# Early operand copies and a split accumulation start for the branch-B projection, with prefetched branch-A and residual inputs around the merge phase

A Trainium2 kernel in Tile, reviewed for correctness before it was run.

## The reference

~~~python
import math, functools
import jax, jax.numpy as jnp
from jax import lax
import numpy as np
D_MODEL = 1024
BATCH = 1
SEQ = 512
DEPTH = 1
DEC_BATCH = 1
DEC_SEQ = 64
PAST_LEN = 256
CHUNK = 64
N_META = 16
Q_BLOCK = 128
EPS = 1e-6
NEG_INF = -1e30
A_HEADS = 8
A_HEAD_DIM = 64
A_V_DIM = 2 * A_HEAD_DIM
A_QK_WIDTH = A_HEADS * 2 * A_HEAD_DIM
A_V_WIDTH = A_HEADS * A_V_DIM
A_SCALE = A_HEAD_DIM ** -0.5
N_BUCKETS = 32
MAX_DISTANCE = 128
B_HEADS = 8
B_HEAD_DIM = 128
B_WIDTH = B_HEADS * B_HEAD_DIM
B_SCALE = B_HEAD_DIM ** -0.5
CONV_WIDTH = 4
GDN_BLOCK = 64
D_FF = 4 * D_MODEL
OFF_KA = A_QK_WIDTH
OFF_VA = OFF_KA + A_QK_WIDTH
OFF_B = OFF_VA + A_V_WIDTH
OFF_Z = OFF_B + 3 * B_WIDTH
OFF_BETA = OFF_Z + B_WIDTH
OFF_ALPHA = OFF_BETA + B_HEADS
OFF_GA = OFF_ALPHA + B_HEADS
OFF_GB = OFF_GA + D_MODEL
N_IN = OFF_GB + D_MODEL
SPLITS = (OFF_KA, OFF_VA, OFF_B, OFF_Z, OFF_BETA, OFF_ALPHA, OFF_GA, OFF_GB)
kernel_name = "hybrid_diffattn_gdn_stream_step"
def _rmsnorm(x, w):
    xf = x.astype(jnp.float32)
    y = xf * lax.rsqrt(jnp.mean(xf * xf, axis=-1, keepdims=True) + EPS)
    return (y * w.astype(jnp.float32)).astype(x.dtype)
def _l2norm(x):
    xf = x.astype(jnp.float32)
    return xf * lax.rsqrt(jnp.sum(xf * xf, axis=-1, keepdims=True) + EPS)
def _lambda_init(layer):
    return 0.8 - 0.6 * math.exp(-0.3 * layer)
def _rel_bias(q_pos, k_pos, table):
    rel = k_pos[None, :] - q_pos[:, None]
    half = N_BUCKETS // 2
    exact = half // 2
    n = jnp.abs(rel)
    large = exact + (jnp.log(jnp.maximum(n, 1).astype(jnp.float32) / exact)
                     / math.log(MAX_DISTANCE / exact) * (half - exact)).astype(jnp.int32)
    large = jnp.minimum(large, half - 1)
    bucket = jnp.where(rel > 0, half, 0) + jnp.where(n < exact, n, large)
    return jnp.transpose(jnp.take(table, bucket, axis=0).astype(jnp.float32), (2, 0, 1))
def _diff_core(q, k, v, bias, mask, lam):
    s = jnp.einsum("bqhmd,bkhmd->bmhqk", q, k).astype(jnp.float32) * A_SCALE + bias
    if mask is not None:
        s = jnp.where(mask, s, NEG_INF)
    p = jax.nn.softmax(s, axis=-1)
    w = p[:, 0] - lam * p[:, 1]
    return jnp.einsum("bhqk,bkhe->bqhe", w.astype(v.dtype), v)
def _key_end(last_tok, total):
    if last_tok < N_META:
        return N_META
    c = (last_tok - N_META) // CHUNK + 1
    return min(total, N_META + c * CHUNK)
def _prompt_attend(q, k, v, lam, rel_table):
    total = q.shape[1]
    pos = jnp.arange(total)
    cid = jnp.where(pos < N_META, 0, 1 + (pos - N_META) // CHUNK)
    outs = []
    for s in range(0, total, Q_BLOCK):
        e = min(s + Q_BLOCK, total)
        kend = _key_end(e - 1, total)
        bias = _rel_bias(pos[s:e], pos[:kend], rel_table)
        mask = cid[s:e, None] >= cid[None, :kend]
        outs.append(_diff_core(q[:, s:e], k[:, :kend], v[:, :kend], bias, mask, lam))
    return jnp.concatenate(outs, axis=1)
def _sample_attend(q, k, v, lam, rel_table, k_past, v_past):
    bsz, past = k_past.shape[0], k_past.shape[1]
    t = q.shape[1]
    k_all = jnp.concatenate([k_past.reshape(bsz, past, A_HEADS, 2, A_HEAD_DIM).astype(k.dtype), k], axis=1)
    v_all = jnp.concatenate([v_past.astype(v.dtype), v], axis=1)
    pos_k = jnp.arange(past + t)
    bias = _rel_bias(pos_k[past:], pos_k, rel_table)
    return _diff_core(q, k_all, v_all, bias, None, lam)
def _causal_conv(x, w):
    return lax.conv_general_dilated(x, w[:, None, :].astype(x.dtype), window_strides=(1,), padding="VALID",
                                    dimension_numbers=("NWC", "WIO", "NWC"),
                                    feature_group_count=x.shape[-1])
def _gated_delta(q, k, v, g, beta, s0):
    bsz, t = q.shape[0], q.shape[1]
    c = GDN_BLOCK
    n = -(-t // c)
    pad = n * c - t
    def prep(a):
        a = jnp.pad(a, [(0, 0), (0, pad)] + [(0, 0)] * (a.ndim - 2))
        a = a.reshape((bsz, n, c) + a.shape[2:])
        return jnp.moveaxis(a, [1, 2], [0, 3])
    q, k, v, g, beta = prep(q), prep(k), prep(v), prep(g), prep(beta)
    g = jnp.cumsum(g, axis=-1)
    tri_incl = jnp.tril(jnp.ones((c, c), dtype=bool))
    tri_strict = jnp.tril(jnp.ones((c, c), dtype=bool), -1)
    decay = jnp.exp(jnp.where(tri_incl, g[..., :, None] - g[..., None, :], -jnp.inf))
    kb = k * beta[..., None]
    lmat = jnp.where(tri_strict, jnp.einsum("...id,...jd->...ij", kb, k) * decay, 0.0)
    amat = lmat + jnp.eye(c, dtype=lmat.dtype)
    u = lax.linalg.triangular_solve(amat, v * beta[..., None], left_side=True, lower=True, unit_diagonal=True)
    w = lax.linalg.triangular_solve(amat, kb * jnp.exp(g)[..., None], left_side=True, lower=True,
                                    unit_diagonal=True)
    def step(s, xs):
        qc, kc, uc, wc, gc, dc = xs
        v_new = uc - jnp.einsum("bhcd,bhde->bhce", wc, s)
        intra = jnp.einsum("bhid,bhjd->bhij", qc, kc) * dc
        o = jnp.einsum("bhcd,bhde->bhce", qc * jnp.exp(gc)[..., None], s) + jnp.einsum("bhij,bhje->bhie", intra, v_new)
        glast = gc[..., -1]
        s = s * jnp.exp(glast)[..., None, None] + jnp.einsum(
            "bhcd,bhce->bhde", kc * jnp.exp(glast[..., None] - gc)[..., None], v_new)
        return s, o
    s_fin, o = lax.scan(step, s0, (q, k, u, w, g, decay))
    o = jnp.moveaxis(o, [0, 3], [1, 2])
    o = o.reshape((bsz, n * c) + o.shape[3:])[:, :t]
    return o, s_fin
def _layer(x, attend, conv_past, ssm0, lam_init, p):
    f32 = jnp.float32
    bsz, t, _ = x.shape
    h = _rmsnorm(x, p["norm1"])
    proj = h @ p["w_in"]
    qa, ka, va, qkv_b, z_b, beta_b, alpha_b, gate_a, gate_b = jnp.split(proj, SPLITS, axis=-1)
    qa = _rmsnorm(qa.reshape(bsz, t, A_HEADS, 2, A_HEAD_DIM), p["q_norm"])
    ka = _rmsnorm(ka.reshape(bsz, t, A_HEADS, 2, A_HEAD_DIM), p["k_norm"])
    va = va.reshape(bsz, t, A_HEADS, A_V_DIM)
    lam = (jnp.exp(jnp.sum(p["lambda_q1"].astype(f32) * p["lambda_k1"].astype(f32)))
           - jnp.exp(jnp.sum(p["lambda_q2"].astype(f32) * p["lambda_k2"].astype(f32))) + lam_init)
    o_a = attend(qa, ka, va, lam)
    o_a = (_rmsnorm(o_a, p["sub_norm"]) * (1.0 - lam_init)).reshape(bsz, t, A_V_WIDTH)
    conv_in = jnp.concatenate([conv_past.astype(qkv_b.dtype), qkv_b], axis=1)
    new_conv = conv_in[:, conv_in.shape[1] - (CONV_WIDTH - 1):]
    qkv = jax.nn.silu(_causal_conv(conv_in, p["conv_w"]).astype(f32)).reshape(bsz, t, 3, B_HEADS, B_HEAD_DIM)
    qb = _l2norm(qkv[:, :, 0]) * B_SCALE
    kb = _l2norm(qkv[:, :, 1])
    vb = qkv[:, :, 2]
    beta = jax.nn.sigmoid(beta_b.astype(f32))
    g = -jnp.exp(p["A_log"].astype(f32)) * jax.nn.softplus(alpha_b.astype(f32) + p["dt_bias"].astype(f32))
    o_b, s_new = _gated_delta(qb, kb, vb, g, beta, ssm0.astype(f32))
    z = jax.nn.silu(z_b.astype(f32)).reshape(bsz, t, B_HEADS, B_HEAD_DIM)
    o_b = (_rmsnorm(o_b, p["gdn_norm"]) * z).reshape(bsz, t, B_WIDTH).astype(x.dtype)
    y_a = o_a @ p["w_br_a"]
    y_b = o_b @ p["w_br_b"]
    mix = jax.nn.sigmoid(gate_a + p["b_gate"][0]) * y_a + jax.nn.sigmoid(gate_b + p["b_gate"][1]) * y_b
    x = x + mix @ p["w_out"]
    h2 = _rmsnorm(x, p["norm2"])
    x = x + jnp.square(jax.nn.relu(h2 @ p["w_up"])) @ p["w_down"]
    k_rows = ka.reshape(bsz, t, A_HEADS, 2 * A_HEAD_DIM)
    return x, k_rows, va, s_new.astype(ssm0.dtype), new_conv
def setup_inputs(seed: int = 0) -> dict:
    key = jax.random.key(seed)
    ks = jax.random.split(key, 32)
    f32 = jnp.float32
    def nrm(k, shape, scale):
        return jax.random.normal(k, shape, f32) * scale
    dt = jnp.exp(jax.random.uniform(ks[20], (DEPTH, B_HEADS), f32, math.log(1e-3), math.log(1e-1)))
    return {
        "x_prompt": nrm(ks[0], (BATCH, SEQ, D_MODEL), 1.0),
        "x_sample": nrm(ks[1], (DEC_BATCH, DEC_SEQ, D_MODEL), 1.0),
        "cache_attn_k": nrm(ks[2], (DEPTH, DEC_BATCH, PAST_LEN, A_HEADS, 2 * A_HEAD_DIM), 1.0),
        "cache_attn_v": nrm(ks[3], (DEPTH, DEC_BATCH, PAST_LEN, A_HEADS, A_V_DIM), 1.0),
        "state_gdn": nrm(ks[4], (DEPTH, DEC_BATCH, B_HEADS, B_HEAD_DIM, B_HEAD_DIM), 0.05),
        "state_conv": nrm(ks[5], (DEPTH, DEC_BATCH, CONV_WIDTH - 1, 3 * B_WIDTH), 1.0),
        "meta_tokens": nrm(ks[6], (N_META, D_MODEL), 1.0),
        "rel_bias": nrm(ks[7], (N_BUCKETS, A_HEADS), 0.1),
        "norm1": 1.0 + nrm(ks[8], (DEPTH, D_MODEL), 0.02),
        "w_in": nrm(ks[9], (DEPTH, D_MODEL, N_IN), D_MODEL ** -0.5),
        "b_gate": nrm(ks[10], (DEPTH, 2, D_MODEL), 0.02),
        "q_norm": 1.0 + nrm(ks[11], (DEPTH, A_HEAD_DIM), 0.02),
        "k_norm": 1.0 + nrm(ks[12], (DEPTH, A_HEAD_DIM), 0.02),
        "lambda_q1": nrm(ks[13], (DEPTH, A_HEAD_DIM), 0.1),
        "lambda_k1": nrm(ks[14], (DEPTH, A_HEAD_DIM), 0.1),
        "lambda_q2": nrm(ks[15], (DEPTH, A_HEAD_DIM), 0.1),
        "lambda_k2": nrm(ks[16], (DEPTH, A_HEAD_DIM), 0.1),
        "sub_norm": 1.0 + nrm(ks[17], (DEPTH, A_V_DIM), 0.02),
        "conv_w": nrm(ks[18], (DEPTH, CONV_WIDTH, 3 * B_WIDTH), CONV_WIDTH ** -0.5),
        "A_log": jnp.log(jax.random.uniform(ks[19], (DEPTH, B_HEADS), f32, 1.0, 16.0)),
        "dt_bias": dt + jnp.log(-jnp.expm1(-dt)),
        "gdn_norm": 1.0 + nrm(ks[21], (DEPTH, B_HEAD_DIM), 0.02),
        "w_br_a": nrm(ks[22], (DEPTH, A_V_WIDTH, D_MODEL), A_V_WIDTH ** -0.5),
        "w_br_b": nrm(ks[23], (DEPTH, B_WIDTH, D_MODEL), B_WIDTH ** -0.5),
        "w_out": nrm(ks[24], (DEPTH, D_MODEL, D_MODEL), D_MODEL ** -0.5),
        "norm2": 1.0 + nrm(ks[25], (DEPTH, D_MODEL), 0.02),
        "w_up": nrm(ks[26], (DEPTH, D_MODEL, D_FF), D_MODEL ** -0.5),
        "w_down": nrm(ks[27], (DEPTH, D_FF, D_MODEL), D_FF ** -0.5),
    }
def reference(x_prompt, x_sample, cache_attn_k, cache_attn_v, state_gdn, state_conv, meta_tokens, rel_bias,
              norm1, w_in, b_gate, q_norm, k_norm, lambda_q1, lambda_k1, lambda_q2, lambda_k2, sub_norm,
              conv_w, A_log, dt_bias, gdn_norm, w_br_a, w_br_b, w_out, norm2, w_up, w_down):
    bp = x_prompt.shape[0]
    bs = x_sample.shape[0]
    xp = jnp.concatenate([jnp.broadcast_to(meta_tokens[None].astype(x_prompt.dtype), (bp, N_META, D_MODEL)),
                          x_prompt], axis=1)
    xs = x_sample
    kp_l, vp_l, sp_l, cp_l, ks_l, vs_l, ss_l, cs_l = [], [], [], [], [], [], [], []
    for l in range(DEPTH):
        p = {"norm1": norm1[l], "w_in": w_in[l], "b_gate": b_gate[l], "q_norm": q_norm[l], "k_norm": k_norm[l],
             "lambda_q1": lambda_q1[l], "lambda_k1": lambda_k1[l], "lambda_q2": lambda_q2[l],
             "lambda_k2": lambda_k2[l], "sub_norm": sub_norm[l], "conv_w": conv_w[l], "A_log": A_log[l],
             "dt_bias": dt_bias[l], "gdn_norm": gdn_norm[l], "w_br_a": w_br_a[l], "w_br_b": w_br_b[l],
             "w_out": w_out[l], "norm2": norm2[l], "w_up": w_up[l], "w_down": w_down[l]}
        lam_init = _lambda_init(l)
        xp, kp, vp, sp, cp = _layer(
            xp, functools.partial(_prompt_attend, rel_table=rel_bias),
            jnp.zeros((bp, CONV_WIDTH - 1, 3 * B_WIDTH), state_conv.dtype),
            jnp.zeros((bp, B_HEADS, B_HEAD_DIM, B_HEAD_DIM), state_gdn.dtype), lam_init, p)
        xs, ks_, vs_, ss, cs = _layer(
            xs, functools.partial(_sample_attend, rel_table=rel_bias, k_past=cache_attn_k[l], v_past=cache_attn_v[l]),
            state_conv[l], state_gdn[l], lam_init, p)
        kp_l.append(kp); vp_l.append(vp); sp_l.append(sp); cp_l.append(cp)
        ks_l.append(ks_); vs_l.append(vs_); ss_l.append(ss); cs_l.append(cs)
    y_prompt = xp[:, N_META:]
    y_sample = xs
    return (y_prompt, y_sample, jnp.stack(kp_l), jnp.stack(vp_l), jnp.stack(sp_l), jnp.stack(cp_l),
            jnp.stack(ks_l), jnp.stack(vs_l), jnp.stack(ss_l), jnp.stack(cs_l))
_drawn_inputs = setup_inputs
def setup_inputs(seed=0):
    import zlib
    import numpy as np
    out = dict(_drawn_inputs(seed))
    spreads = {}
    factors = {'b_gate': 8.0,
     'q_norm': 6.68,
     'k_norm': 3.103,
     'lambda_k1': 3.682,
     'lambda_k2': 3.315,
     'sub_norm': 87.524,
     'gdn_norm': 118.691,
     'norm2': 11.666,
     'cache_attn_k': 8.0,
     'cache_attn_v': 8.0,
     'rel_bias': 3.217}
    for name, (base, spread) in spreads.items():
        noise = np.random.default_rng([zlib.crc32(name.encode()), seed]).standard_normal(out[name].shape)
        drawn = base * np.exp(spread * noise) if base else spread * noise
        out[name] = __import__('jax').numpy.asarray(drawn.astype(out[name].dtype))
    for name, factor in factors.items():
        out[name] = (out[name] * factor).astype(out[name].dtype)
    return out
~~~

## The kernel before

This version passed the check below.

Parts that the change does not touch are left out, as marked.

~~~python
from collections import deque
from contextlib import ExitStack
import concourse.bass as bass
import concourse.tile as tile
from concourse import mybir
from concourse._compat import with_exitstack
F32 = mybir.dt.float32
F32R = mybir.dt.float32r
I32 = mybir.dt.int32
AF = mybir.ActivationFunctionType
ALU = mybir.AluOpType
AX = mybir.AxisListType
PSUM = bass.MemoryType.PSUM
DRAM = bass.MemoryType.DRAM
P = 128
KC = 8
D = 1024
T = 592
TP = 528
H = 8
TILES = [(0, 80), (80, 128), (208, 128), (336, 128), (464, 128)]
NT = 5
SPLIT = 336
HALVES = ((0, SPLIT), (SPLIT, T))
N0, TQ = 16, 576
QHALVES = ((0, 288), (288, 576))
TH = TQ // 2
QTILES = [(0, 128), (128, 128), (256, 128), (384, 128), (512, 64)]
OFF_QA, OFF_KA, OFF_VA, OFF_B, OFF_Z, OFF_BA, OFF_GA, OFF_GB = 0, 1024, 2048, 3072, 6144, 7168, 7184, 8208
EPS = 1e-6
A_SCALE = 64 ** -0.5
B_SCALE = 128 ** -0.5
LAM0 = 0.2
NB = 32
BVW = 720
NEG = -1e30
PG = 3
QUANTUM = 8
AHEAD, BACKLOG, BANK = -400, 6000, 0
SC = 3
WT = 2
HELD = 3
MASKED = -32768.0
THR = [0, 1, 2, 3, 4, 5, 6, 7, 8, 12, 16, 23, 32, 46, 64, 91]
class Pace:
    FIX = {"PE": 20, "DVE": 65, "ACT": 180, "POOL": 110, "SP": 450, "SW": 1000}
# ... lines 47 to 53 left out
    def region(x):
# ... lines 55 to 60 left out
        return x.tensor.name, (p, p + n0, f, f + n)
    def free(self, x):
        return max([u[2] for u in self.uses.get(self.region(x[:])[0], [])], default=0.0)
    def store(self, queue, dst, src):
        k, r = self.region(src)
        self.stores.append((self.after(k, r, "", False), (k, self.region(dst)[0]), lambda: queue.dma_start(dst, src)))
    def flush(self, now=1e30, key=None):
        go = [s for s in self.stores if key in s[1] or key is None and s[0] <= now]
        self.stores = [s for s in self.stores if s not in go]
        for s in go:
            s[2]()
    def fresh(self, x, t):
        self.uses[self.region(x[:])[0]] = [((0, P, 0, 1 << 30), "", t, True)]
    def after(self, key, r, eng, write):
        t = 0.0
        for q, e, end, w in self.uses.get(key, ()):
# ... lines 77 to 143 left out
class Tags:
# ... lines 145 to 149 left out
    def tile(self, shape, dtype, name, tag):
        n = self.bufs.get(tag, 1)
        x = self.pl.tile(shape, dtype, name=name, tag=tag, bufs=n)
# ... lines 153 to 159 left out
class Task:
    def __init__(self, nm, src, c0, body, need=None, seven=False):
        self.nm, self.src, self.c0, self.body = nm, src, c0, body
        self.need = need or (lambda: True)
# ... lines 164 to 175 left out
):
    nc = tc.nc
    pace = Pace()
    V, S, G, TE, Q = (Engine(pace, e, n) for e, n in ((nc.vector, "DVE"), (nc.scalar, "ACT"), (nc.gpsimd, "POOL"),
                                                      (nc.tensor, "PE"), (nc.sync, "SP")))
    ctx.enter_context(tc.manual_schedule())
    def pool(name, side="left", **kw):
        return tc.tile_pool(name=name, bufs=1, side=side, reuse_waits="tile", **kw)
    dp = ctx.enter_context(tc.tile_pool(name="dram", bufs=1, space=DRAM))
    pg = Tags(pace, ctx.enter_context(tc.tile_pool(name="pg", bufs=1, space=PSUM)), pg=PG)
    pt = Tags(pace, ctx.enter_context(tc.tile_pool(name="pt", bufs=1, space=PSUM)), pt=8 - PG)
# ... lines 187 to 192 left out
    def bank(name):
        return pt.tile([P, 512], F32, name=name, tag="pt")
# ... lines 195 to 197 left out
    def small(pl, n, tag):
        small_n[0] += 1
        return pl.tile([P, n], F32, name=f"{tag}{small_n[0]}", tag=tag)
# ... lines 201 to 208 left out
    def rsqrt_steps(v_, y_, t_):
# ... lines 210 to 216 left out
        V.scalar_tensor_tensor(y_, t_, 1.5 * k, y_, ALU.add, ALU.mult)
    def split(hi, lo, src):
        S.copy(hi, src)
        V.tensor_tensor(lo, src, hi.bitcast(F32), ALU.subtract)
# ... lines 221 to 231 left out
    def stream(tasks):
# ... lines 233 to 244 left out
        def load(tag):
# ... lines 246 to 250 left out
            def go():
                raw[i, k] = pl.tile([P, 4, 256], F32, name=f"wr_{t.nm}{k}", tag=tag)
# ... lines 253 to 266 left out
        def block(i):
            held.append({x: wp.tile([P, KC, 256], F32R, name=f"{x}_{tasks[i].nm}", tag=x) for x in ("wh", "wl")})
# ... lines 269 to 285 left out
        def seven_steps(i):
# ... lines 287 to 291 left out
            def s1():
                (_, a21), (_, a22) = quarters(0), quarters(1)
                st["s"] = late["wx"].tile([P, 4, 256], F32, name=f"s_{tasks[i].nm}", tag="ws")
# ... lines 295 to 318 left out
        for tag in ("wr0", "wr4"):
            load(tag)
        yield False
        own = {}
        def before(i):
            if i >= len(tasks) or tasks[i].src is None:
                return []
            if not tasks[i].seven:
                return plain_steps(i)
            b, own[i] = seven_steps(i)
            return b
        first = before(0)
        for k in (0, 1, 2, 4):
            first[k][1]()
        yield False
        for k in (3, 5):
            first[k][1]()
        for i, t in enumerate(tasks):
            while not t.need():
                rest()
                yield False
            ahead = deque(own.pop(i, []))
            ahead.extend(before(i + 1))
            w = wts.get(i, [])
            for n, x in enumerate(t.body(w if t.seven or not w else (w[0]["wh"], w[0]["wl"]))):
                if n >= (0 if t.seven else 1) and ahead and "start" in done and x is None:
                    if ahead[0][0] is None or ahead[0][0]():
                        ahead.popleft()[1]()
                rest()
                yield x is None
            for b in w:
                b["free"] = True
            held[:] = [b for b in held if not b["free"]]
            while ahead:
                assert ahead[0][0] is None or ahead[0][0]()
                ahead.popleft()[1]()
    def drive(until):
        idle = 0
        while not until():
            on = main is not None and next(main, False)
            idle = 0 if on else idle + 1
            assert idle < 1000
# ... lines 361 to 363 left out
            for c in list(chains):
                now = pace.t["PE"]
                if c.ready > now + AHEAD or max(pace.t[e] for e in ("DVE", "ACT", "POOL")) > now + BACKLOG:
                    continue
                pace.ready = 0.0
                r = next(c.gen, c)
                if r is c:
                    chains.remove(c)
                elif r or pace.ready:
                    c.ready, idle = r or pace.ready, 0
        pace.flush()
    def feat(xh, xl, nm, evac, m=P, ms=(0, P), halves=QHALVES, after="start", last=None, turn=False):
        def body(w):
            parts, full = [(h, c) for h in range(len(ms)) for c in (halves[::-1] if turn and h else halves)], deque()
            if "start" not in done:
                parts.sort(key=lambda x: x[1])
            for h, (a, b) in parts:
                while len(full) == PG:
                    yield False
                ps = pg.tile([P, 512], F32, name=f"pg_{nm}{h}{a}", tag="pg")
                n = 0
                for kc in range(KC):
                    for ww, xx in ((w[0], xh), (w[0], xl), (w[1], xh)):
                        xk = xx[kc] if isinstance(xx, list) else xx[:, kc]
                        TE.matmul(ps[:m, :b - a], ww[:, kc, ms[h]:ms[h] + m], xk[:, a:b], start=n == 0, stop=n == 3 * KC - 1)
                        n += 1
                        if n % QUANTUM == 0 and n < 3 * KC:
                            yield
                full.append((h, ps[:m, :b - a], a, b))
                if last and h == len(ms) - 1 and b == TQ:
                    done.add(last[0])
                    while last[1] not in done:
                        yield False
                while full and after in done:
                    evac(*full.popleft())
                yield
        return body
    SEVEN = {1: (0, 0, 0, "a"), 6: (0, 3, 6, "b"), 7: (0, 1, 3, "c"), 5: (0, 2, 4, "d"),
             2: (1, 0, 1, "a"), 4: (1, 1, 5, "c"), 3: (1, 2, 2, "d")}
    EVEN = [(p, range(4)) for p in SEVEN]
    LATE = [(p, range(3)) for p in (1, 6, 7, 5)] + [(p, range(3, 4)) for p in (1, 6, 7, 5)] + [(p, range(4)) for p in (2, 4, 3)]
    def seven(xs, nm, evac, late_pair=None, after=None):
        def body(w):
            ps, n = {}, 0
            for p, ks in LATE if late_pair else EVEN:
                blk, m, x, bk = SEVEN[p]
                if bk not in ps:
                    pl, tag = (pg, "pg") if bk in "ac" else (pt, "pt")
                    ps[bk] = pl.tile([P, 512], F32, name=f"p{bk}_{nm}", tag=tag)[:, :TH]
                for k in ks:
                    while late_pair and k == 3 and late_pair + "t" * (p in (1, 6, 7, 5)) not in done:
                        yield False
                    wh, wl = (w[blk][y][:, 4 * (m // 2) + k, (m % 2) * P:(m % 2) * P + P] for y in ("wh", "wl"))
                    xh, xl = (y[:, x] for y in xs[k])
                    for i, (ww, xx) in enumerate(((wh, xh), (wh, xl), (wl, xh))):
                        TE.matmul(ps[bk], ww, xx, start=p in (1, 6, 7, 5) and k == 0 and i == 0, stop=k == 3 and i == 2,
                                  skip_group_check=True)
                        n += 1
                        if k == 3 and i == 2:
                            w[0]["free"] = p in (5, 2, 4, 3)
                            while p == 5 and after and after not in done:
                                yield False
                            evac(p, ps[bk])
                        elif n < 6:
                            continue
                        n = 0
                        yield
        return body
    def tok(xh, xl, nm, evac):
        def body(w):
            for t, (c0, n_) in enumerate(TILES):
                ps = pg.tile([P, 512], F32, name=f"pg_{nm}{t}", tag="pg")
                n = 0
                for kc in range(KC):
                    for xx, ww in ((xh, w[0]), (xl, w[0]), (xh, w[1])):
                        TE.matmul(ps[:n_, :256], xx[:, kc, c0:c0 + n_], ww[:, kc, :], start=n == 0, stop=n == 3 * KC - 1)
                        n += 1
                        if n % QUANTUM == 0 and n < 3 * KC:
                            yield
                evac(t, n_, ps[:n_, :256])
                yield
        return body
    ident = cp.tile([P, P], F32, name="ident")
    ups = early.tile([P, 2 * P], F32, name="ups")
    UP = (ups[:, 0:128], ups[:, 128:256])
    identr = early.tile([P, P], F32R, name="identr")
    onesr = cp.tile([P, P], F32R, name="onesr")
    lowr = early.tile([P, 2, P], F32R, name="lowr")
    nmr = early.tile([P, 2, P], F32R, name="nmr")
    kn_bc = early.tile([P, 64], F32, name="kn_bc")
    vec1 = cp.tile([P, 120], F32, name="vec1")
    vec2 = early.tile([P, 75], F32, name="vec2")
# ... lines 456 to 459 left out
    bgh = cp.tile([P, 16], F32, name="bgh")
    lam = cp.tile([P, 1], F32, name="lam")
    g_t = early.tile([P, NT, 8], F32, name="g_t")
    beta_t = early.tile([P, NT, 8], F32, name="beta_t")
    gh_t = early.tile([P, NT, 8], F32R, name="gh_t")
    gl_t = early.tile([P, NT, 8], F32R, name="gl_t")
    kdec = early.tile([P, NT, 8], F32, name="kdec")
    egl = early.tile([P, NT + 1, 8], F32, name="egl")
    rn = early.tile([P, 4, 2, NT, 4], F32, name="rn")
    cs_t = early.tile([P, 2, 72], F32, name="cs_t")
    bv_d = dp.tile([H, BVW], F32, name="bv_d")
    bias_d = dp.tile([H, P, BVW], F32, name="bias_d")
    th_d = [[dp.tile([P, TQ], F32, name=f"th_d{i}{j}") for j in range(KC)] for i in range(2)]
    qkv_d = [[dp.tile([P, 640 if i == 2 else T], F32, name=f"qkv_d{i}{j}") for j in range(4)] for i in range(3)]
    at_d = [dp.tile([H, P, NT, P], F32, name=f"at_d{i}") for i in range(3)]
    oa_d, mb_d = ([dp.tile([P, TQ], F32, name=f"{nm}{j}") for j in range(KC)] for nm in ("oa_d", "mb_d"))
    z_d = [dp.tile([4, P, TQ], F32, name=f"z_d{g}") for g in range(2)]
    ob_d = dp.tile([H, P, T], F32, name="ob_d")
    m_d = [dp.tile([4, 20, 32, 32], F32, name=f"m_d{i}") for i in range(2)]
    yi_d = [dp.tile([80, 1024], F32, name=f"yi_d{i}") for i in range(2)]
    hp_cm = pool("hidden")
    hp = hp_cm.__enter__()
    hh = hp.tile([P, KC, T], F32R, name="hh")
    hl = hp.tile([P, KC, T], F32R, name="hl")
    hq, lq = (x[:, :, N0:T] for x in (hh, hl))
    ob = [x[:, :, 0:TQ] for x in (hh, hl)]
    def load_x(pl, t):
        xt = pl.tile([P, D], F32, name=f"x_s{t}", tag="xt")
        if t == 0:
            Q.dma_start(xt[0:16], meta)
            Q.dma_start(xt[16:80], x_prompt[0, 0:64])
        elif t < 4:
            Q.dma_start(xt, x_prompt[0, 128 * t - 64:128 * t + 64])
        else:
            Q.dma_start(xt[0:64], x_prompt[0, 448:512])
            Q.dma_start(xt[64:128], x_sample[0])
        return xt
    def begin(sp):
        n1 = sp.tile([1, D], F32, name="n1", tag="n1")
        ss = sp.tile([P, NT], F32, name="ss", tag="ss")
        v1 = sp.tile([P, P], F32, name="v1", tag="v1")
        v2 = sp.tile([P, P], F32, name="v2", tag="v2")
        xts = [load_x(sp, t) for t in range(3)]
        Q.dma_start(n1, norm1)
        Q.dma_start(ident, consts[:, 0:P])
# ... lines 505 to 507 left out
        next(main)
        xts += [load_x(sp, t) for t in range(3, NT)]
        Q.dma_start(v1[0:96], conv_w[0].rearrange("w (c p) -> (w c) p", p=P))
        Q.dma_start(v1[96:112], b_gate[0].rearrange("w (c p) -> (w c) p", p=P))
# ... lines 512 to 521 left out
        def square(t):
            n = TILES[t][1]
            jk = sp.tile([P, D], F32, name=f"jk{t}", tag="jk")
            S.activation(jk[:n], xts[t][:n], AF.Square, accum_out=ss[:n, t:t + 1])
        def scale(t, r):
            n = TILES[t][1]
            xns[t] = sp.tile([P, D], F32, name=f"xn{t}", tag="xn")
            for q in range(2):
                cs = slice(512 * q, 512 * q + 512)
                V.scalar_tensor_tensor(xns[t][:n, cs], xts[t][:n, cs], r[:n], n1_bc[q][:n], ALU.mult, ALU.mult)
        def turn(t):
            c0, n = TILES[t]
            rest = []
            for q in range(2):
                pv = bank(f"pxt{t}{q}").rearrange("p (k c) -> p k c", k=4)
                for k in range(4):
                    TE.transpose(pv[:, k, :n], xns[t][:n, (4 * q + k) * P:(4 * q + k + 1) * P], ident[:n, :n])
                hi, lo = (x[:, 4 * q:4 * q + 4, c0:c0 + n] for x in (hh, hl))
                S.copy(hi, pv[:, :, :n])
                rest.append((lo, pv[:, :, :n], hi.bitcast(F32)))
# ... lines 542 to 578 left out
    def ba_load(sp):
        raw = sp.tile([P, KC, 16], F32, name="ba_r", tag="a2")
        ba.extend([sp.tile([P, KC, 16], F32R, name=f"ba_{x}", tag=f"ba{x}") for x in "hl"])
        G.dma_start(raw, w_in[0][:, OFF_BA:OFF_BA + 16].rearrange("(k p) n -> p k n", p=P))
        split(ba[0], ba[1], raw)
    def prepare(sp):
        low, half = (sp.tile([P, 2, P], F32, name=x, tag="a2") for x in ("low", "half"))
        bc = sp.tile([P, 16], F32, name="bc", tag="bc")
        lam_bc = sp.tile([P, 256], F32, name="lam_bc", tag="a2")
# ... lines 588 to 599 left out
        sms = sp.tile([P, 9, NT, 16], F32, name="sms", tag="L")
# ... lines 601 to 645 left out
        lp = sp.tile([P, 2, 64], F32, name="lp", tag="lp")
# ... lines 647 to 654 left out
        rb = sp.tile([NB, H], F32, name="rb", tag="rb")
        oh = sp.tile([NB, BVW], F32, name="oh", tag="L")
        bvs = sp.tile([H, BVW], F32, name="bvs", tag="Yb")
# ... lines 658 to 667 left out
        hide = sp.tile([64, 4, 64], F32, name="hide", tag="hide")
# ... lines 669 to 673 left out
    PIECES = (((0, TP, 0), (TP, T, 3)), ((0, 80, 0), (128, 576, -48), (576, 640, -45)))
    def conv_silu(i, pre, ch, dst, nm, padded):
        while i > 1 and f"cv{i - 2}" not in done:
            yield
        cv = db.tile([P, 595], F32, name=f"cv_{nm}", tag="cv")
# ... lines 679 to 703 left out
    def new_qkv(g, part):
        return db.tile([P, 4, 640 if part == 2 else T], F32, name=f"{'qkv'[part]}T{g}", tag=f"{'qkv'[part]}T")
    def delta_tasks(g):
        out = []
        for part, c in ((1, 0), (1, 1), (0, 0), (0, 1), (2, 0), (2, 1)):
            def evac(h, ps, a, b, part=part, c=c):
# ... lines 710 to 712 left out
                if a == 0:
                    finish_convs(1 + 2 * g)
                    pl, tag = (gp, "gth") if g and h else (db, "pre")
                    pre = qkv[nm] = pl.tile([P, 598], F32, name=f"pre_{nm}", tag=tag)
# ... lines 717 to 731 left out
    def delta(g):
# ... lines 733 to 744 left out
        ktok = [db.tile([P, 4, P], F32, name=f"ktok{g}{t}", tag="ktok") for t in range(NT)]
        intra = [db.tile([P, 4, P], F32, name=f"intra{g}{t}", tag="intra") for t in range(NT)]
        M = db.tile([P, NT, 4, P], F32, name=f"M{g}", tag="M")
# ... lines 748 to 751 left out
        for s in range(NT + 1):
# ... lines 753 to 758 left out
            if s:
                t, n = s - 1, TILES[s - 1][1]
                for i in range(8):
                    jk = db.tile([P, P], F32, name=f"djk{g}{t}{i}", tag="djk")
# ... lines 763 to 780 left out
        for s in range(NT + 2):
# ... lines 782 to 788 left out
            if 0 <= t1 < NT:
# ... lines 790 to 805 left out
                decs[t1], egs[t1] = (db.tile([P, 4, P], F32, name=f"{x}{g}{t1}", tag="a2") for x in ("dec", "eg"))
# ... lines 807 to 814 left out
            if s < NT:
# ... lines 816 to 818 left out
                gus[s] = [db.tile([P, 4, P], F32R, name=f"gu{g}{s}{i}", tag="a2") for i in range(2)]
# ... lines 820 to 828 left out
        L = db.tile([P, 1024], F32, name=f"L{g}", tag="L")
        Yb = db.tile([P, 1024], F32, name=f"Yb{g}", tag="Yb")
# ... lines 831 to 838 left out
        for c in range(31, 0, -1):
            w = 32 - c
            tmp = db.tile([P, 256], F32, name=f"itmp{g}{c}", tag="itmp")
# ... lines 842 to 847 left out
        yd, ydT, zt = (db.tile([P, 20, 32], F32, name=f"{x}{g}", tag=x) for x in ("yd", "ydT", "zt"))
# ... lines 849 to 851 left out
        yT64 = db.tile([64, 20, 64], F32, name=f"yT64{g}", tag="yT64")
# ... lines 853 to 884 left out
        z2 = db.tile([P, 16, 64], F32, name=f"z2{g}", tag="L")
# ... lines 886 to 901 left out
        a2 = lambda nm: db.tile([P, 4, P], F32, name=f"{nm}{g}", tag="a2")
# ... lines 903 to 905 left out
        for t, (c0, n) in enumerate(TILES):
# ... lines 907 to 909 left out
            if t == 0:
                R = vtok[0]
            else:
# ... lines 913 to 919 left out
                R = a2(f"R{t}")
# ... lines 921 to 953 left out
            for h in range(4):
                jk = db.tile([P, P], F32, name=f"ojk{g}{t}{h}", tag="djk")
# ... lines 956 to 997 left out
    def conv_out():
# ... lines 999 to 1004 left out
        for s, dst in ((0, conv_prompt), (1, conv_sample)):
            o = db.tile([72, P], F32, name=f"cso{s}", tag="cso")
# ... lines 1007 to 1009 left out
    def gate_tasks(which, off, cs):
        out = []
        for c in cs:
            def evac(h, ps, a, b, c=c):
                j = 2 * c + h
                if a == 0:
                    gts["g"] = gp.tile([P, TQ], F32, name=f"gt{which}{j}", tag="gth")
# ... lines 1017 to 1022 left out
    def z_tasks(cs):
        out = []
        for c in cs:
            def evac(h, ps, a, b, c=c):
                j = 2 * c + h
                if a == 0:
                    finish_convs(0)
                    gts["z"] = gp.tile([P, TQ], F32, name=f"zt{j}", tag="gth")
# ... lines 1031 to 1039 left out
    def attn_tasks(p):
        def evac(i):
            def f(t, n, ps):
                x = ep.tile([P, 256], F32, name=f"st{p}{i}{t}", tag="st")
# ... lines 1044 to 1050 left out
                if i < 2:
                    jk = ep.tile([P, 256], F32, name=f"sq{p}{i}{t}", tag="sq")
# ... lines 1053 to 1070 left out
    UNITS = [(16, 128, 144), (144, 128, 272), (272, 128, 400), (400, 128, 528), (TP, 64, 320)]
    NU = 5
    def attend_prep(hd):
# ... lines 1074 to 1076 left out
        q, k, v = x = [ab_.tile([P, NT, P], F32, name=f"{'qkv'[i]}{hd}", tag="qk" if i < 2 else "v") for i in range(3)]
# ... lines 1078 to 1081 left out
        past = ab_.tile([P, 2, 2, P], F32, name=f"past{hd}", tag="past")
# ... lines 1083 to 1095 left out
        bias = ab_.tile([P, T], F32, name=f"bias{hd}", tag="bias")
        Q.dma_start(bias, flat(bias_d[hd], P - 1, [[BVW - 1, P], [1, T]]))
        qT = [ab_.tile([P, T], F32R, name=f"aqT{hd}{i}", tag=f"aqT{i}") for i in range(2)]
        kT = [ab_.tile([P, TP + 320], F32R, name=f"akT{hd}{i}", tag=f"akT{i}") for i in range(2)]
        osb = ab_.tile([P, NU, P], F32, name=f"osb{hd}", tag="osb")
        oss = ab_.tile([P, NU], F32, name=f"oss{hd}", tag="aoss")
# ... lines 1102 to 1125 left out
    def attend():
# ... lines 1127 to 1140 left out
        def soft(un):
# ... lines 1142 to 1144 left out
            both = ab_.tile([P, T + TP], F32, name=f"sc{hd}{u}", tag="sc")
# ... lines 1146 to 1148 left out
            mx = un["mx"] = ab_.tile([P, 6], F32, name=f"mx{hd}{u}", tag="mx")
# ... lines 1150 to 1165 left out
        def turn(un):
# ... lines 1167 to 1174 left out
            wT = un["wT"] = ab_.tile([P, 5, P], F32, name=f"wT{hd}{u}", tag="wT")
# ... lines 1176 to 1182 left out
        def values(un):
# ... lines 1184 to 1191 left out
            jk = ab_.tile([P, P], F32, name=f"ajk{hd}{u}", tag="ajk")
            S.activation(jk[:n], osb[:n, u], AF.Square, accum_out=oss[:n, u:u + 1])
        def finish(hd):
            osb, oss = heads[hd][5:]
            yield pace.free(oss)
            r = rsqrt(ab_, oss, NU, 1.0 / P, EPS, tag="aor")
            V.tensor_scalar(r, r, 1.0 - LAM0, None, ALU.mult)
            yield
            for u, (q0, n, _) in enumerate(UNITS):
                V.tensor_scalar(osb[:n, u], osb[:n, u], r[:n, u:u + 1], None, ALU.mult)
            yield
            oaT = ab_.tile([P, TQ], F32, name=f"oaT{hd}", tag="oaT")
            for us in ((0, 1, 2, 3), (4,)):
                ps = bank(f"pot{hd}{us[0]}")
                b0 = QTILES[us[0]][0]
                for u in us:
                    q0, n = QTILES[u]
                    TE.transpose(ps[:, q0 - b0:q0 - b0 + n], osb[:n, u], ident[:n, :n])
                w = q0 + n - b0
                S.activation(oaT[:, b0:b0 + w], ps[:, :w], AF.Copy, scale=sub_col)
            store(oa_d[hd], oaT)
            done.add(f"oa{hd}")
        def unit(i):
            un = {"hu": divmod(i, NU)}
            hd, u = un["hu"]
            before = [f"set{hd}"] + [f"sc{i - 1}"] * (i > 0) + [f"wT{i - SC}"] * (i >= SC)
            while not has(*before)() or pt.when("pt", 4 if u == 3 else 2) > pace.t["PE"] + BANK:
                yield
            if u == 0:
                yield max(pace.free(x) for i in (1, 2) for x in heads[hd][i])
            scores(un)
            soft(un)
# ... lines 1224 to 1226 left out
            yield
            while i >= WT and f"unit{i - WT}" not in done:
                yield
            turn(un)
            done.add(f"wT{i}")
            yield
# ... lines 1233 to 1237 left out
    def load_ob():
        while not has("delta0", "delta1")():
            yield
        obs = []
        for j in range(KC):
            obs.append(ab_.tile([P, TQ], F32, name=f"ma{j}", tag="ob"))
            Q.dma_start(obs[j], ob_d[j][:, N0:T])
            yield
        while "hidden" not in done:
            yield
        for j in range(KC):
            split(ob[0][:, j], ob[1][:, j], obs[j])
        done.add("ob")
    def br_b_tasks():
        out = []
        for c in range(4):
            def evac(h, ps, a, b, c=c):
                j = 2 * c + h
                if a == 0:
                    gts["b"] = gp.tile([P, TQ], F32, name=f"thb{j}", tag="gth")
                    Q.dma_start(gts["b"], th_d[1][j])
                th = gts["b"]
                V.scalar_tensor_tensor(th[:, a:b], th[:, a:b], 1.0, ps, ALU.add, ALU.mult)
                if b == TQ:
                    store(mb_d[j], th)
            def body(w, c=c, evac=evac):
                yield from feat(ob[0], ob[1], f"bb{c}", evac)(w)
                if c == 3:
                    done.add("br_b")
            out.append(Task(f"bb{c}", w_br_b[0], c * 256, body, has("ob") if c < HELD else has("merge")))
        return out
    def br_a_tasks():
        out = []
        for c in range(4):
            def evac(h, ps, a, b, c=c):
                j = 2 * c + h
                if a == 0:
                    gts["a"] = [gp.tile([P, TQ], F32, name=f"{nm}{j}", tag="gth") for nm in ("tha", "mbr")]
# ... lines 1276 to 1278 left out
                V.scalar_tensor_tensor(th[:, a:b], th[:, a:b], 1.0, ps, ALU.add, ALU.mult)
                if b == TQ:
                    V.tensor_tensor(th, th, mb, ALU.add)
                    split(late["mxh"][j], late["mxl"][j], th)
            def body(w, c=c, evac=evac):
                yield from feat(late["oh"], late["ol"], f"ba{c}", evac)(w)
                if c == 3:
                    done.add("br_a")
            out.append(Task(f"ba{c}", w_br_a[0], c * 256, body, has("oa")))
        return out
    late = {}
    def load_oa():
        for j in range(KC):
            a = mg.tile([P, TQ], F32, name=f"oa{j}", tag="oa")
            Q.dma_start(a, oa_d[j])
            yield
            split(late["oh"][j], late["ol"][j], a)
        done.add("oa")
    def residual():
        x1 = late["x1"]
        for t, (c0, n) in enumerate(QTILES):
            xt = mg.tile([P, D], F32, name=f"x_r{t}", tag="xt")
            G.dma_start(xt[:n], x_prompt[0, c0:c0 + n] if t < 4 else x_sample[0])
            yield pace.free(xt) + 4000
            for q in range(2):
                pv = bank(f"pxr{t}{q}").rearrange("p (k c) -> p k c", k=4)
                for k in range(4):
                    TE.transpose(pv[:, k, :n], xt[:n, (4 * q + k) * P:(4 * q + k + 1) * P], ident[:n, :n])
                S.copy(x1[:, 4 * q:4 * q + 4, c0:c0 + n], pv[:, :, :n])
                yield
        done.add("resid")
    def out_tasks():
        out = []
        for c in range(4):
            def evac(h, ps, a, b, c=c):
                j = 2 * c + h
                x1 = late["x1"]
                V.scalar_tensor_tensor(x1[:, j, a:b], ps, 0.5, x1[:, j, a:b], ALU.mult, ALU.add)
                if b == TQ:
                    chains.append(Chain(norm2_part(j)))
            def body(w, c=c, evac=evac):
                yield from feat(late["mxh"], late["mxl"], f"o{c}", evac)(w)
                if c == 3:
                    done.add("out")
            out.append(Task(f"o{c}", w_out[0], c * 256, body, has("tail")))
        return out
    def norm2_part(j):
        x1, h2h, h2l = late["x1"], late["h2h"][j], late["h2l"][j]
        S.activation(h2h, x1[:, j], AF.Copy, scale=n2_col(j))
        V.scalar_tensor_tensor(h2l, x1[:, j], n2_col(j), h2h.bitcast(F32), ALU.mult, ALU.subtract)
        while j and f"sq{j - 1}" not in done:
            yield
        if j == 0:
            S.activation(late["rstd2"], x1[:, j], AF.Square)
        else:
            sq = gp.tile([P, TQ], F32, name=f"sq2{j}", tag="gth")
            S.activation(sq, x1[:, j], AF.Square)
            yield
            V.tensor_tensor(late["rstd2"], late["rstd2"], sq, ALU.add)
        done.add(f"sq{j}")
        if j == KC - 1:
            done.add("h2")
            chains.insert(0, Chain(token_norm()))
    def token_norm():
        yield pace.free(late["rstd2"]) + 1500
        ps = bank("pss")
        for t, (c0, n) in enumerate(QTILES):
            TE.matmul(ps[:n, t:t + 1], late["rstd2"][:, c0:c0 + n], onesr[:, 0:1].bitcast(F32), start=True, stop=True)
        ss = small(rp, NT, "n2s")
        V.memset(ss, 1.0)
# ... lines 1349 to 1362 left out
    def up_task(i):
        us[i] = [None, None]
        t = {}
        def evac(h, ps, a, b):
            if "r" not in t:
                us[i][:] = [ml.tile([P, 7, TH], F32R, name=f"u{x}{i}", tag=f"u{x}{i % 5}") for x in "hl"]
                t["r"] = ml.tile([P, 4, TH], F32, name=f"r{i}", tag="r", bufs=2)
# ... lines 1370 to 1391 left out
    def down_tasks(qd):
        out = []
        for c in range(4):
            def evac(p, ps, c=c):
                x1 = late["x1"]
                if qd == 0 and p == 1 and c % 2 == 0:
                    late.setdefault("G", {})[c] = gp.tile([P, 2, TH], F32, name=f"G{c}", tag="gth")
# ... lines 1399 to 1405 left out
                if qd == 3 and p == 6:
                    x2 = x1[:, 2 * c + 1].rearrange("p (a b) -> p a b", a=2)
                    VG(2.1, TQ).tensor_tensor(x2, x2, g[:, None, :].to_broadcast([P, 2, TH]), ALU.add)
                    VG(2.1, TH).tensor_tensor(x12, x12, g, ALU.add)
                if qd == 3 and p == 3:
                    chains.append(Chain(write_y(c)))
            def body(w, c=c, evac=evac):
                yield from seven([us[4 * qd + k] for k in range(4)], f"dn{qd}{c}", evac, f"u{4 * qd + 3}" if qd == 3 and c == 0 else None)(w)
            out.append(Task(f"dn{qd}{c}", w_down[0][qd * 1024:(qd + 1) * 1024], c * 256, body,
                            has(*[f"u{4 * qd + k}" for k in range(3 + (qd < 3))]), seven=True))
        return out
    def write_y(c):
        x1 = late["x1"]
        cs = slice(256 * c, 256 * c + 256)
        yield
        while "y" not in late:
            yield
        for t, (c0, n) in enumerate(QTILES):
# ... lines 1424 to 1426 left out
            o = late["y"].tile([P, 256], F32, name=f"yo{t}{c}", tag="yo", bufs=10)
# ... lines 1428 to 1432 left out
    def ba_body(w):
        baT.append(db.tile([16, T], F32, name="baT", tag="yd"))
        def evac(h, ps, a, b):
            S.copy(baT[0][:, a:b], ps)
            if b == T:
                done.add("ba")
        yield from feat(hh, hl, "ba", evac, m=16, ms=(0,), halves=HALVES)(ba)
    first, second = delta_tasks(0), delta_tasks(1)
    attn = [t for p in range(4) for t in attn_tasks(p)]
    tasks = first[:4] + [Task("ba", None, 0, ba_body)] + first[4:] + second + z_tasks(range(4)) + attn[:6]
    tasks += gate_tasks(1, OFF_GB, range(4)) + attn[6:] + gate_tasks(0, OFF_GA, range(4))
    tasks += br_b_tasks() + br_a_tasks() + out_tasks()
# ... lines 1445 to 1449 left out
    main = stream(tasks)
    with pool("start", side="right") as sp_:
        sp = Tags(pace, sp_, rsv=2, rsy=2, rst=2, xt=5, jk=2, xn=5)
        begin(sp)
    with pool("delta", side="right") as db_:
        db = Tags(pace, db_, ktok=5, intra=5, pre=2, cv=2, a2=8, cso=2)
        ba_load(db)
        chains.append(Chain(prepare(db)))
        chains += [Chain(delta(g)) for g in range(2)]
        chains.append(Chain(conv_out()))
        drive(lambda: not chains and has("delta0", "delta1")())
    with pool("attn", side="right") as at_:
        ab_ = Tags(pace, at_, qk=4, v=3, past=3, sc=SC, mx=6, wT=WT, ob=8, aoss=3, bias=2, osb=3,
                   aqT0=2, aqT1=2, akT0=2, akT1=2)
        done.add("attn")
        chains += [Chain(attend_prep(hd)) for hd in range(H)] + attend() + [Chain(load_ob())]
        drive(lambda: "ob" in done and not chains)
    early_cm.__exit__(None, None, None)
    with pool("mix", side="right") as mp:
        for nm in ("mxh", "mxl"):
            late[nm] = [mp.tile([P, TQ], F32R, name=f"{nm}{j}", tag=f"{nm}{j}") for j in range(KC)]
        with pool("merge", side="right") as mg_:
            mg = Tags(pace, mg_, oa=2, xt=1)
            for nm in ("oh", "ol"):
                late[nm] = [mg.tile([P, TQ], F32R, name=f"{nm}{j}", tag=f"{nm}{j}") for j in range(KC)]
            done.add("merge")
            chains.append(Chain(load_oa()))
            drive(has("br_b"))
            hp_cm.__exit__(None, None, None)
            xp = ctx.enter_context(pool("x1"))
            late["wx"] = Tags(pace, xp)
            late["x1"] = xp.tile([P, KC, TQ], F32, name="x1")
            late["rstd2"] = xp.tile([P, TQ], F32, name="rstd2")
            rp = Tags(pace, xp)
            chains.append(Chain(residual()))
            drive(has("br_a", "resid"))
        h2_cm = pool("h2")
        h2 = h2_cm.__enter__()
        late["h2h"], late["h2l"] = ([h2.tile([P, TQ], F32R, name=f"h2{x}{j}", tag=f"h2{x}{j}") for j in range(KC)] for x in "hl")
        done.add("tail")
        drive(lambda: "norm2" in done and not chains)
    with pool("mlp", side="right") as ml:
        done.add("mlp")
        drive(has("up", "u15"))
        h2_cm.__exit__(None, None, None)
        late["y"] = ctx.enter_context(pool("y"))
        drive(has(*[f"y{c}" for c in range(4)]))
_INS = ['x_prompt', 'x_sample', 'cache_attn_k', 'cache_attn_v', 'state_gdn', 'state_conv', 'meta_tokens', 'rel_bias',
        'norm1', 'w_in', 'b_gate', 'q_norm', 'k_norm', 'lambda_q1', 'lambda_k1', 'lambda_q2', 'lambda_k2', 'sub_norm',
        'conv_w', 'A_log', 'dt_bias', 'gdn_norm', 'w_br_a', 'w_br_b', 'w_out', 'norm2', 'w_up', 'w_down']
_OUTS = [((1, 512, 1024), 'float32'), ((1, 64, 1024), 'float32'), ((1, 1, 528, 8, 128), 'float32'),
# ... lines 1501 to 1503 left out
def _constants():
# ... lines 1505 to 1509 left out
    one = np.ones((P, P), bool)
    parts = [np.eye(P, dtype=bool), up, up & blk, low, low & blk, one & (i < 64)[:, None], one & (i >= 64)[:, None]]
    cst = np.concatenate([x.astype(np.float32) for x in parts], axis=1)
    rel = np.arange(BVW) - 591
    n = np.abs(rel)
# ... lines 1515 to 1517 left out
def kernel(**inputs):
    import numpy as _np
    import concourse.bacc as _bacc
    import concourse.tile as _tile
    from concourse import mybir as _mybir
    from concourse.bass_utils import run_bass_kernel_spmd as _run
    nc = _bacc.Bacc("TRN2", target_bir_lowering=False, num_devices=1)
    arrays, args = {}, []
    cst, oh = _constants()
    for name, a in [("consts", cst), ("onehot", oh)] + [(n, inputs[n]) for n in _INS]:
        a = _np.ascontiguousarray(a)
        arrays[f"in_{name}_dram"] = a
        args.append(nc.dram_tensor(f"in_{name}_dram", a.shape, _mybir.dt.from_np(a.dtype), kind="ExternalInput").ap())
    for i, (shape, dtype) in enumerate(_OUTS):
        dt = _mybir.dt.from_np(_np.dtype(dtype))
        args.append(nc.dram_tensor(f"out_{i}_dram", shape, dt, kind="ExternalOutput").ap())
# ... lines 1534 to 1538 left out
~~~

## The change

The change shortens the PE bubble between the last gate projection and the branch-B projection. Three of the eight K chunks of the GDN output get SBUF tiles of their own, so they can be split into high and low parts while the hidden activations are still being read. The first branch-B task then starts three PSUM groups on those chunks before it turns to the other five. Attention outputs are loaded in one batch when the merge pool opens, and residual rows are fetched one tile ahead with two buffers.

~~~diff
--- before.py
+++ after.py
@@ -39,8 +39,9 @@
 AHEAD, BACKLOG, BANK = -400, 6000, 0
 SC = 3
 WT = 2
 HELD = 3
+OWN = 3
 MASKED = -32768.0
 THR = [0, 1, 2, 3, 4, 5, 6, 7, 8, 12, 16, 23, 32, 46, 64, 91]
 class Pace:
     FIX = {"PE": 20, "DVE": 65, "ACT": 180, "POOL": 110, "SP": 450, "SW": 1000}
@@ -371,32 +372,42 @@
                     chains.remove(c)
                 elif r or pace.ready:
                     c.ready, idle = r or pace.ready, 0
         pace.flush()
-    def feat(xh, xl, nm, evac, m=P, ms=(0, P), halves=QHALVES, after="start", last=None, turn=False):
+    def feat(xh, xl, nm, evac, m=P, ms=(0, P), halves=QHALVES, after="start", last=None, turn=False, lead=0):
         def body(w):
             parts, full = [(h, c) for h in range(len(ms)) for c in (halves[::-1] if turn and h else halves)], deque()
             if "start" not in done:
                 parts.sort(key=lambda x: x[1])
+            begun = {}
+            for h, (a, b) in parts[:PG if lead else 0]:
+                ps = begun[h, a] = pg.tile([P, 512], F32, name=f"pg_{nm}{h}{a}", tag="pg")
+                for kc in range(lead):
+                    for i, (ww, xx) in enumerate(((w[0], xh), (w[0], xl), (w[1], xh))):
+                        TE.matmul(ps[:m, :b - a], ww[:, kc, ms[h]:ms[h] + m], xx[kc][:, a:b], start=kc == i == 0, stop=False)
+                yield
             for h, (a, b) in parts:
                 while len(full) == PG:
                     yield False
-                ps = pg.tile([P, 512], F32, name=f"pg_{nm}{h}{a}", tag="pg")
-                n = 0
-                for kc in range(KC):
+                ps = begun.pop((h, a), None)
+                k0 = 0 if ps is None else lead
+                if not k0:
+                    ps = pg.tile([P, 512], F32, name=f"pg_{nm}{h}{a}", tag="pg")
+                n = 3 * k0
+                for kc in range(k0, KC):
                     for ww, xx in ((w[0], xh), (w[0], xl), (w[1], xh)):
                         xk = xx[kc] if isinstance(xx, list) else xx[:, kc]
                         TE.matmul(ps[:m, :b - a], ww[:, kc, ms[h]:ms[h] + m], xk[:, a:b], start=n == 0, stop=n == 3 * KC - 1)
                         n += 1
                         if n % QUANTUM == 0 and n < 3 * KC:
                             yield
                 full.append((h, ps[:m, :b - a], a, b))
+                while full and after in done:
+                    evac(*full.popleft())
                 if last and h == len(ms) - 1 and b == TQ:
                     done.add(last[0])
                     while last[1] not in done:
                         yield False
-                while full and after in done:
-                    evac(*full.popleft())
                 yield
         return body
     SEVEN = {1: (0, 0, 0, "a"), 6: (0, 3, 6, "b"), 7: (0, 1, 3, "c"), 5: (0, 2, 4, "d"),
              2: (1, 0, 1, "a"), 4: (1, 1, 5, "c"), 3: (1, 2, 2, "d")}
@@ -481,9 +492,9 @@
     hp = hp_cm.__enter__()
     hh = hp.tile([P, KC, T], F32R, name="hh")
     hl = hp.tile([P, KC, T], F32R, name="hl")
     hq, lq = (x[:, :, N0:T] for x in (hh, hl))
-    ob = [x[:, :, 0:TQ] for x in (hh, hl)]
+    ob = [[], []]
     def load_x(pl, t):
         xt = pl.tile([P, D], F32, name=f"x_s{t}", tag="xt")
         if t == 0:
             Q.dma_start(xt[0:16], meta)
@@ -1242,12 +1253,19 @@
         for j in range(KC):
             obs.append(ab_.tile([P, TQ], F32, name=f"ma{j}", tag="ob"))
             Q.dma_start(obs[j], ob_d[j][:, N0:T])
             yield
+        for j in range(OWN):
+            for o in ob:
+                o.append(late["own"].tile([P, TQ], F32R, name=f"own{j}{len(ob[0])}", tag=f"own{j}{len(o)}{o is ob[0]}"))
+            split(ob[0][j], ob[1][j], obs[j])
+            yield
         while "hidden" not in done:
             yield
-        for j in range(KC):
-            split(ob[0][:, j], ob[1][:, j], obs[j])
+        for j in range(OWN, KC):
+            for o, x in zip(ob, (hh, hl)):
+                o.append(x[:, j, 0:TQ])
+            split(ob[0][j], ob[1][j], obs[j])
         done.add("ob")
     def br_b_tasks():
         out = []
         for c in range(4):
@@ -1260,9 +1278,9 @@
                 V.scalar_tensor_tensor(th[:, a:b], th[:, a:b], 1.0, ps, ALU.add, ALU.mult)
                 if b == TQ:
                     store(mb_d[j], th)
             def body(w, c=c, evac=evac):
-                yield from feat(ob[0], ob[1], f"bb{c}", evac)(w)
+                yield from feat(ob[0], ob[1], f"bb{c}", evac, lead=OWN if c == 0 else 0)(w)
                 if c == 3:
                     done.add("br_b")
             out.append(Task(f"bb{c}", w_br_b[0], c * 256, body, has("ob") if c < HELD else has("merge")))
         return out
@@ -1279,27 +1297,36 @@
                 V.scalar_tensor_tensor(th[:, a:b], th[:, a:b], 1.0, ps, ALU.add, ALU.mult)
                 if b == TQ:
                     V.tensor_tensor(th, th, mb, ALU.add)
                     split(late["mxh"][j], late["mxl"][j], th)
+                    done.add(f"ba{j}")
             def body(w, c=c, evac=evac):
                 yield from feat(late["oh"], late["ol"], f"ba{c}", evac)(w)
                 if c == 3:
                     done.add("br_a")
             out.append(Task(f"ba{c}", w_br_a[0], c * 256, body, has("oa")))
         return out
     late = {}
     def load_oa():
-        for j in range(KC):
-            a = mg.tile([P, TQ], F32, name=f"oa{j}", tag="oa")
-            Q.dma_start(a, oa_d[j])
-            yield
+        for a in late["oa"]:
+            yield pace.free(a)
+            j = late["oa"].index(a)
             split(late["oh"][j], late["ol"][j], a)
         done.add("oa")
     def residual():
         x1 = late["x1"]
-        for t, (c0, n) in enumerate(QTILES):
-            xt = mg.tile([P, D], F32, name=f"x_r{t}", tag="xt")
-            G.dma_start(xt[:n], x_prompt[0, c0:c0 + n] if t < 4 else x_sample[0])
+        xts = deque()
+        for t in range(-1, NT):
+            if t < NT - 1:
+                c0, n = QTILES[t + 1]
+                xts.append(mg.tile([P, D], F32, name=f"x_r{t + 1}", tag="xt"))
+                G.dma_start(xts[-1][:n], x_prompt[0, c0:c0 + n] if t < 3 else x_sample[0])
+            if t < 0:
+                while "ba0" not in done:
+                    yield
+                continue
+            c0, n = QTILES[t]
+            xt = xts.popleft()
             yield pace.free(xt) + 4000
             for q in range(2):
                 pv = bank(f"pxr{t}{q}").rearrange("p (k c) -> p k c", k=4)
                 for k in range(4):
@@ -1457,8 +1484,10 @@
         chains.append(Chain(prepare(db)))
         chains += [Chain(delta(g)) for g in range(2)]
         chains.append(Chain(conv_out()))
         drive(lambda: not chains and has("delta0", "delta1")())
+    own_cm = pool("own")
+    late["own"] = own_cm.__enter__()
     with pool("attn", side="right") as at_:
         ab_ = Tags(pace, at_, qk=4, v=3, past=3, sc=SC, mx=6, wT=WT, ob=8, aoss=3, bias=2, osb=3,
                    aqT0=2, aqT1=2, akT0=2, akT1=2)
         done.add("attn")
@@ -1468,14 +1497,18 @@
     with pool("mix", side="right") as mp:
         for nm in ("mxh", "mxl"):
             late[nm] = [mp.tile([P, TQ], F32R, name=f"{nm}{j}", tag=f"{nm}{j}") for j in range(KC)]
         with pool("merge", side="right") as mg_:
-            mg = Tags(pace, mg_, oa=2, xt=1)
+            mg = Tags(pace, mg_, oa=8, xt=2)
+            late["oa"] = [mg.tile([P, TQ], F32, name=f"oa{j}", tag="oa") for j in range(KC)]
+            for j in range(KC):
+                G.dma_start(late["oa"][j], oa_d[j])
             for nm in ("oh", "ol"):
                 late[nm] = [mg.tile([P, TQ], F32R, name=f"{nm}{j}", tag=f"{nm}{j}") for j in range(KC)]
             done.add("merge")
             chains.append(Chain(load_oa()))
             drive(has("br_b"))
+            own_cm.__exit__(None, None, None)
             hp_cm.__exit__(None, None, None)
             xp = ctx.enter_context(pool("x1"))
             late["wx"] = Tags(pace, xp)
             late["x1"] = xp.tile([P, KC, TQ], F32, name="x1")
~~~

## The check

The check is the build for the chip, then a run in the instruction-level simulator with its race detector on. The run must end, and the outputs must be finite and agree with the reference within bounds. The ways it can end:

A. it passes
B. a data race: two accesses to the same memory (SBUF, PSUM or DRAM) that nothing orders, a PSUM bank conflict among them
C. a semaphore race: a wait that different increments can meet, or an increment or clear that is not ordered with a wait and can change what the wait sees
D. deadlock or hang: instructions wait on each other for ever, whether the build finds the cycle, the simulator stops, or the run times out
E. NaN or inf turns up in an output or on the way
F. wrong values: finite, but they differ from the reference by more than the check allows
G. a read of memory that was never written or still holds another tile's data, or an access out of bounds
H. the build refuses the kernel: no space, an operand or instruction that the hardware rules do not allow, or a check of the builder such as low-precision accumulation
I. the chip stops the program with an error

## The review, before the run

**Split accumulation in `feat`.** With `lead=3`, `parts[:PG]` opens three `pg` tiles, each a full `[P, 512]` F32 bank, and `pg` has three slots.
- `start=kc == i == 0` is true once per bank. The resumed loop begins at `n = 3 * k0 = 9`, so `start` stays false, and `stop` falls at n = 23. Each bank gets 9 + 15 = 24 matmuls.
- The Trainium skill's "PSUM — Partial Sum Buffer" says a starting matmul clears written-bits only in its own bank. Three open groups in three banks therefore do not disturb one another. Main-stream groups already stay open across chain matmuls in other banks.
- The fourth part allocates after part 0 has been evacuated, so its slot is free in program order.
- The task still yields 12 times (3 + 2·3 + 3), so the weight steps in `ahead` keep their count.

**Own tiles.** Names run own00, own01, own11, own12, own22, own23, and the tags are distinct through `{o is ob[0]}`. Each tile is written over all of `TQ` by `split` before any matmul reads it. Chunks 3 to 7 still wait for `"hidden"` before overwriting `hh` and `hl`. Both `ob` lists are filled in place before `done.add("ob")`, and `br_b` tasks need `"ob"` or the later `"merge"`.

**Pool order.** `own` opens on the left after `hidden` and closes just before `hp_cm.__exit__`, so the order is last in, first out. `"br_b"` is set after the last matmul on those tiles has been emitted. `x1` and `h2` reuse the bytes later with tile-level waits.

**Attention loads.** `drive` ends with `pace.flush()`, so every deferred `oa_d` store is issued before the `G.dma_start` loads. The `oa_d` tiles are tracked, so each load waits for its store's completion. That wait is the ordering "DMA: Bandwidth & Descriptors" asks for, since queues alone give none. Eight tiles meet `oa=8`. `index(a)` finds the right j by identity.

**Residual prefetch.** Two `xt` slots hold at most two live tiles. `x_r2` reuses the slot of `x_r0` after that tile's transposes have been emitted. `t < 3` selects the prompt for tiles 0 to 3 and the sample for tile 4. The `"ba0"` wait is met by `br_a`, which needs only `"oa"`, so there is no cycle.

**Evacuation moved ahead of the `last` wait.** For a task whose `after` is already done, this only evacuates sooner. It would hang a task that has `after` unmet, `turn` set and a `last` wait on its third part. `full` would hold three entries, and `while len(full) == PG: yield False` never drains. The visible uses suggest `last` is the `"hidden"`/`"ob"` handshake on the final gate task, with `after="start"` long done. The call itself is not shown.

**Space, the least trusted place.**
- Own tiles add 6 × 2304 = 13,824 bytes per partition during attention.
- The visible attention tiles total about 99.5 KB, so about 113.4 KB with `own`. The visible delta tiles total about 112.0 KB beside the same `early` and `hidden` pools.
- The new peak is therefore only about 1.3 KB above one that already fitted.
- Merge holds mix 36.9 KB, `oh`/`ol` 36.9 KB, `oa` 18.4 KB and `xt` 8.2 KB, about 100.4 KB, with `early` gone. That is below the attention phase.
- The remaining left-side pools are not visible, so the slack cannot be proved, but `OWN = 3` looks sized for it.

**Numerics.** The K order within each bank is unchanged and so are the values. F32R operands still come from `split`.

Chances: A 76%, B 2%, C 1%, D 8%, E 1%, F 2%, G 1%, H 8%, I 1%.

Forecast: A

## The result

The version passed the check. It also gave the right result on a Trainium2 chip.

## Which parts matter

Each of these was run through the same check:

- the change without its part at lines 380 to 393 (from `for h, (a, b) in parts:`) of the kernel before: was refused by the build ("AssertionError:  /   line 1556, in kernel: stream_step_kernel(tc, *args) /   line 1475, in stream_step_kernel: drive(lambda: not chains and has("delta0", "delta1")())")
- the change without its part at lines 1291 to 1301 (from `for j in range(KC):`) of the kernel before: passed the check

## Why

**The ordering in `feat`.** With `lead=OWN`, the new prologue opens three `pg` tiles, one for each of the three slots that `PG = 3` gives.
- `start=kc == i == 0` holds once per bank, and nine products follow with `stop=False`.
- The resumed loop sets `n = 3 * k0`, which is 9. So `start=n == 0` stays false and `stop` falls on the 24th matmul.
- The Trainium skill's "PSUM — Partial Sum Buffer" says a starting matmul clears written-bits in its own bank only. Three open groups in three banks therefore keep their sums.
- Had the resumed loop begun at `n = 0`, its first matmul would have started the bank again and replaced the nine products already there. `stop`, tested at n = 23, would also never have been set, so the sums would be wrong unless a group check refused the kernel first (not run).

**The drain.** In a task without `last`, nothing stands between the old and the new place of the evacuation loop, so the move changes nothing there. The fourth part takes a slot only after `evac(*full.popleft())` has been emitted for the first.

The refused run shows how much hangs on that loop. Taking out lines 380 to 393 also takes out the newly inserted loop, while the deletion of the old one, a few lines further down, stays.
- The line numbers bear this out. The prologue adds 7 lines, the resume adds a net 3 and the moved loop adds 2, which is 12. The changed file's delta-phase `drive` stands at line 1487, and the run reports 1475.
- With no `evac` left, `full` reaches `PG` after three parts. The fourth part then stays at `while len(full) == PG:`.
- `assert idle < 1000` in `drive` is the natural end of that. The inner frame of the AssertionError is elided.

So that run shows that one evacuation loop must remain. It says nothing about whether the prologue is needed.

**Operand tiles.** Chunks 0 to 2 go to fresh `own` tiles, each written over the whole of `TQ` by `split` before the matmuls that read it are emitted. Chunks 3 to 7 overwrite `hh` and `hl`, and these splits still follow `while "hidden" not in done:`. Moving them above that wait could have emitted them ahead of the last readers of the hidden activations (not run).

The pool closes after `drive(has("br_b"))`, and that flag is set only after the last branch-B body. It closes before `hidden`, in last-in first-out order.

**Merge loads.** Each of the eight `oa` tiles has a slot of its own, and `oa_d` is a tracked DRAM tile written by `store(oa_d[hd], oaT)`.

The run with lines 1291 to 1301 left out passed. It goes back to the old `load_oa`, which loads every tile again, and to the one-at-a-time residual. The consumer side of the prefetch is therefore not needed for a right result.

In the new residual, trip t = 1 creates `x_r2` after trip t = 0 has emitted the transposes of `x_r0`, so `xt=2` is enough. With `xt=1`, trip t = 0 would ask for the slot of `x_r0` before its readers exist (not run).

**Not settled.** No run varies `OWN`, removes `lead` alone or moves the evacuation alone. The call that passes `last` is left out above. The pass shows that the build found room, not how much was left.

## On a chip

A simulator pass alone leaves open whether three interleaved accumulation groups and DMA completion behave on silicon as modelled. The skill's PSUM page, measured on trn2, supports the bank-wise clearing, and the reported run on a Trainium2 chip gave the right result. Whether the earlier start shortens the PE bubble is not shown.

## The review in hindsight

The forecast of A was right. The deciding step was the count in `feat`: one `start` per bank, 9 + 15 matmuls, and the fourth slot freed by an evacuation emitted earlier. The review also tied the risk in moving the evacuation to a task with a `last` wait. The refused run shows how badly a missing drain ends.

There is one real flaw, in the space estimate. "about 100.4 KB, with `early` gone. That is below the attention phase" leaves out the `own` pool. That pool stays open until `own_cm.__exit__`, after `drive(has("br_b"))`. With its 13.8 KB, merge comes to about 114.2 KB, slightly above the review's 113.4 KB for attention. On the visible tiles, merge is lower only because the attention phase also carries `early`, whose visible tiles come to about 6.3 KB. The build found room, but the printed comparison did not establish it.

## What to carry to other kernels

When an accumulation is split into a prologue and a resumed loop, count starts, stops and matmuls per PSUM bank, and check that the resumed counter begins past the start condition. When a drain loop is moved, treat the insertion and the deletion as one edit: the run that kept only the deletion was refused by the build. A run with a part left out must be read against what else that part carried before it is taken as proof that a feature is needed.
